# A change to a kernel

A Trainium2 kernel in Tile. Each change is traced through the code before it is run; then its result is given, and at the end why.

## The inputs

From the reference program:

~~~python
D_MODEL = 1024
BATCH = 1
SEQ = 512
DEPTH = 2
GRID_W = 64
CTX_LEN = 256
N_MIXERS = 2
NORM_EPS = 1e-6
ATTN_HEADS = 16
ATTN_KV_HEADS = 4
HEAD_DIM = D_MODEL // ATTN_HEADS
ATTN_GROUP = ATTN_HEADS // ATTN_KV_HEADS
Q_WIDTH = ATTN_HEADS * HEAD_DIM
KV_WIDTH = ATTN_KV_HEADS * HEAD_DIM
QKV_WIDTH = Q_WIDTH + 2 * KV_WIDTH
AXIS_DIM = HEAD_DIM // 2
ROPE_THETA = 10000.0
Q_BLOCK = 128
HGRN_WIDTH = D_MODEL
HGRN_EXPAND = 128
HGRN_HEADS = HGRN_WIDTH // HGRN_EXPAND
HGRN_DK = HGRN_EXPAND
HGRN_DV = HGRN_WIDTH // HGRN_HEADS
HGRN_CHUNK = 64
FFN_HIDDEN = ((8 * D_MODEL // 3 + 255) // 256) * 256
N_ATTN_LAYERS = (DEPTH + 1) // 2
N_HGRN_LAYERS = DEPTH // 2
kernel_name = 'hybrid_gqa_hgrn2_adaln_prefix_dit'
_drawn_inputs = setup_inputs
def setup_inputs(seed: int = 0) -> dict:
    key = jax.random.key(seed)
    ks = jax.random.split(key, 19)
    D = D_MODEL
    def nrm(k, shape, scale):
        return jax.random.normal(k, shape, jnp.float32) * scale
    return {
        'x': nrm(ks[0], (BATCH, SEQ, D), 1.0),
        'c': nrm(ks[1], (BATCH, D), 1.0),
        'ctx': nrm(ks[2], (BATCH, CTX_LEN, D), 1.0),
        'c_ctx': nrm(ks[3], (D,), 1.0),
        'ada_w': nrm(ks[4], (DEPTH, D, 6 * D), 0.5 * D ** -0.5),
        'ada_b': nrm(ks[5], (DEPTH, 6 * D), 0.02),
        'norm_mix_w': 1.0 + nrm(ks[6], (DEPTH, D), 0.05),
        'norm_ffn_w': 1.0 + nrm(ks[7], (DEPTH, D), 0.05),
        'attn_w_qkv': nrm(ks[8], (N_ATTN_LAYERS, D, QKV_WIDTH), D ** -0.5),
        'attn_q_norm': 1.0 + nrm(ks[9], (N_ATTN_LAYERS, HEAD_DIM), 0.05),
        'attn_k_norm': 1.0 + nrm(ks[10], (N_ATTN_LAYERS, HEAD_DIM), 0.05),
        'attn_w_o': nrm(ks[11], (N_ATTN_LAYERS, Q_WIDTH, D), Q_WIDTH ** -0.5),
        'hgrn_w_in': nrm(ks[12], (N_HGRN_LAYERS, D, 5 * HGRN_WIDTH), D ** -0.5),
        'hgrn_lb_logits': nrm(ks[13], (DEPTH, HGRN_WIDTH), 0.5),
        'hgrn_out_norm': 1.0 + nrm(ks[14], (N_HGRN_LAYERS, HGRN_WIDTH), 0.05),
        'hgrn_w_o': nrm(ks[15], (N_HGRN_LAYERS, HGRN_WIDTH, D), HGRN_WIDTH ** -0.5),
        'ffn_w_in': nrm(ks[16], (DEPTH, D, 2 * FFN_HIDDEN), D ** -0.5),
        'ffn_w_out': nrm(ks[17], (DEPTH, FFN_HIDDEN, D), FFN_HIDDEN ** -0.5),
        'final_norm_w': 1.0 + nrm(ks[18], (D,), 0.05),
    }
def setup_inputs(seed=0):
    import zlib
    import numpy as np
    out = dict(_drawn_inputs(seed))
    spreads = {}
    factors = {'ctx': 3.822,
     'norm_mix_w': 3.68,
     'attn_q_norm': 8.0,
     'attn_k_norm': 8.0,
     'hgrn_out_norm': 7.002,
     'norm_ffn_w': 3.188}
    for name, (base, spread) in spreads.items():
        noise = np.random.default_rng([zlib.crc32(name.encode()), seed]).standard_normal(out[name].shape)
        drawn = base * np.exp(spread * noise) if base else spread * noise
        out[name] = __import__('jax').numpy.asarray(drawn.astype(out[name].dtype))
    for name, factor in factors.items():
        out[name] = (out[name] * factor).astype(out[name].dtype)
    return out
~~~

## The kernel

This version passes the check below. Parts that the changes do not touch are left out, as marked.

~~~python
from contextlib import ExitStack
import concourse.bass as bass
import concourse.tile as tile
from concourse import mybir
from concourse.masks import make_identity
from concourse._compat import with_exitstack
F32 = mybir.dt.float32
F32R = mybir.dt.float32r
U8 = mybir.dt.uint8
AF = mybir.ActivationFunctionType
ALU = mybir.AluOpType
AX = mybir.AxisListType
PSUM = bass.MemoryType.PSUM
P = 128
D = 1024
KT = D // P
NL = 512
NC = 256
T = NL + NC
NT = T // P
NLT = NL // P
EPS = 1e-6
HEADS = 16
KVH = 4
HD = 64
HID = 2816
GH = 8
# ... lines 28 to 51 left out
):
    nc = tc.nc
    PE, DVE, ACT, POOL = nc.tensor, nc.vector, nc.scalar, nc.gpsimd
# ... lines 55 to 58 left out
    ring = pool("ring")
# ... lines 60 to 64 left out
    def s2(name):
        if "s2" in psums:
            return psums["s2"].tile([P, 1024], F32, tag="s2", bufs=3, name=name)
        return psums["pool"].tile([P, 1024], F32, tag="s2", bufs=psums["bufs"]["s2"], name=name)
    def bank(name):
        return psums["pool"].tile([P, 512], F32, tag="b", bufs=psums["bufs"]["b"], name=name)
    def tbank(name):
        return psums["pool"].tile([P, 512], F32, tag="t", bufs=psums["bufs"]["t"], name=name)
    def split(hi, lo, src, eng=None, hi_eng=None):
        if hi_eng is None:
# ... lines 75 to 81 stand in the diff
            n *= s
        def get(kind, dt, bufs):
            t = ring.tile([P, 1024], dt, tag=kind, bufs=bufs, name=f"{kind}_{name}")
            t = t[:, :n]
            if len(shape) == 3:
                t = t.rearrange("p (a b) -> p a b", a=shape[1])
            return t
        raw, hi, lo = get("raw", F32, 4), get("whi", F32R, 3), get("wlo", F32R, 3)
        dma(raw, src)
        split(hi, lo, raw, eng, hi_eng)
        return hi, lo
    def mm3(ps, ahi, alo, bhi, blo, first, last, onto=False):
        kw = dict(skip_group_check=True) if onto else {}
        PE.matmul(ps, ahi, bhi, start=first, stop=False, **kw)
        PE.matmul(ps, ahi, blo, start=False, stop=False, **kw)
        PE.matmul(ps, alo, bhi, start=False, stop=last, **kw)
    pin = tc.keep_in_program_order
    class Fill:
        def __init__(self):
            self.gens = []
        def add(self, gen):
            self.gens.append(gen)
        def step(self, n=1):
            while n > 0 and self.gens:
                try:
                    next(self.gens[0])
                    n -= 1
                except StopIteration:
                    self.gens.pop(0)
        def run(self, budget):
            self.credit = getattr(self, "credit", 0.0) + budget
            while self.credit > 0 and self.gens:
                try:
                    self.credit -= next(self.gens[0]) or 1.0
                except StopIteration:
                    self.gens.pop(0)
        def drain(self):
            self.credit = 0.0
            while self.gens:
                self.step(1)
    pes = psum_pool(s2=3, b=2)
    ident = cst.tile([P, P], F32, name="ident")
    make_identity(nc, ident)
    ones = cst.tile([P, P], F32, name="ones")
    POOL.memset(ones, 1.0)
    epst = cst.tile([P, 1], F32, name="epst")
    POOL.memset(epst, EPS)
    mhalf = cst.tile([P, 1], F32, name="mhalf")
    POOL.memset(mhalf, -0.5)
    fold = cst.tile([P, 32], F32, name="fold")
    POOL.tensor_tensor(fold, ident[:, 0:32], ident[:, 32:64], op=ALU.add)
    for i in (64, 96):
        POOL.tensor_tensor(fold, fold, ident[:, i : i + 32], op=ALU.add)
# ... lines 135 to 145 left out
    def ada_mm(pa, mv, k):
        for j, m in enumerate(mv):
            PE.matmul(pa[32 * j : 32 * (j + 1)], cpad[:, k], m, start=(k == 0), stop=(k == KT - 1))
    def ada_put(pa, rows, dst, bias, nch, nk):
# ... lines 150 to 152 left out
        pt = bank("pta")
        for i in range(0, n, P):
            PE.transpose(pt[:, i : i + w], rows[0:w, i : i + P], ident[0:w, 0:w])
        cols = pt[:, 0:n].rearrange("p (c k r) -> p c k r", c=nch, r=32)[:, :, :, 0:2]
        DVE.tensor_tensor(dst, cols, bias.unsqueeze(3).to_broadcast([P, nch, nk, 2]), op=ALU.add)
# ... lines 158 to 160 left out
    def ada_chunk(ch, pa, rows, load):
        pa = (bank("pa") if pa is None else pa)[:, 0:256]
        for k in range(KT):
# ... lines 164 to 167 left out
            yield
        ada_put(pa, rows(), modc[0][:, ch : ch + 1], ada_bias(0, ch, 1), 1, KT)
    def ada_acc(layer, ch, nv, fp, wide):
        part = fp.tile([P, 2, 32], F32, tag="adpart", name=f"adpart{layer}{ch}")
        two = []
        def load(hf, k):
            src = ada_w[layer, :, ch * D + hf * 512 : ch * D + (hf + 1) * 512]
            if not wide:
                raw = fp.tile([P, 512], F32, tag="adraw", bufs=3, name=f"adw{layer}{ch}{hf}{k}")
                dma(raw, src[k * P : (k + 1) * P])
                return raw
            if k % 2 == 0:
                two.append(ring_raw(f"adw{layer}{ch}{hf}{k}"))
                dma(two[-1].rearrange("p (k n) -> p k n", k=2),
                    src[k * P : (k + 2) * P].rearrange("(k p) n -> p k n", p=P))
            return two[-1][:, (k % 2) * 512 : (k % 2) * 512 + 512]
        for hf in range(2):
            accs = [acc_n[:, 0:512] if wide else
                    fp.tile([P, 512], F32, tag=f"adacc{v}", name=f"adacc{layer}{ch}{hf}{v}") for v in range(nv)]
            ahead = 2 if wide else 3
            raws = [load(hf, i) for i in range(ahead)]
            for k in range(KT):
                raw = raws.pop(0)
                for v, a in enumerate(accs):
# ... lines 192 to 196 left out
                    if v == nv - 1 and k + ahead < KT:
                        raws.append(load(hf, k + ahead))
                    yield
            for v, a in enumerate(accs):
                name = f"adt{layer}{ch}{hf}{v}"
                turned = ring_raw(name)[:, 0:512] if wide else fp.tile([P, 512], F32, tag="sw", bufs=2, name=name)
                pin(DVE.transpose(turned, a))
                DVE.tensor_reduce(part[:, v, 16 * hf : 16 * hf + 16], turned.rearrange("p (j r) -> p j r", r=32),
                                  op=ALU.add, axis=AX.X)
                yield
        for _ in range(5):
            yield
        pc = bank(f"adc{layer}{ch}")
        mv = part[:, 0:nv].rearrange("p v (k j) -> p j k v", j=4)
        for j in range(4):
            PE.matmul(pc[32 * j : 32 * (j + 1), 0 : KT * nv], fold, mv[:, j], start=True, stop=True)
        DVE.tensor_tensor(
            modc[layer][:, ch, :, 0:nv], pc[:, 0 : KT * nv].rearrange("p (k v) -> p k v", v=nv),
            cols1[:, 32 + layer * 48 + ch * 8 :][:, 0:KT].unsqueeze(2).to_broadcast([P, KT, nv]), op=ALU.add,
        )
    def ring_raw(name):
        return ring.tile([P, 1024], F32, tag="raw", bufs=4, name=name)
    def sumsq_add(acc, sqp, h, k, first, eng=None, tag="sq", bufs=2, width=T):
        if first:
            ACT.activation(acc, h, AF.Square)
        else:
            sq = sqp.tile([P, width], F32, tag=tag, bufs=bufs, name=f"sq{k}")
            sq = sq[:, : h.shape[1]]
            ACT.activation(sq, h, AF.Square)
            (eng or DVE).tensor_tensor(acc, acc, sq, op=ALU.add)
    def rstd_cols(pl, acc, n, tag="rc", late=False):
        nt = n // P
        pc = bank("ssq")
        for t in range(nt):
            m = PE.matmul(pc[:, 2 * t : 2 * t + 2], acc[:, t * P : (t + 1) * P], ones[:, 0:2], start=True, stop=True)
# ... lines 232 to 244 stand in the diff
                          op0=ALU.mult, op1=ALU.add)
        POOL.tensor_tensor(rc, rc, mhalf.to_broadcast([P, nt]), op=ALU.pow)
        return rc
    def rstd_psum(dg, rc, n, late=False):
        nt = n // P
        dg = dg[:, 0:n].rearrange("p (t q) -> p t q", q=P)
        DVE.tensor_tensor(dg, ident.unsqueeze(1).to_broadcast([P, nt, P]), rc.unsqueeze(2).to_broadcast([P, nt, P]),
                          op=ALU.mult)
        ps = bank("rstd")[:, 0:n]
        for t in range(nt):
            m = PE.matmul(ps[:, t * P : (t + 1) * P], ones, dg[:, t], start=True, stop=True)
# ... lines 256 to 258 left out
    def modulate(es_pool, hs, rst, which, layer, hn_hi, hn_lo, spans):
# ... lines 260 to 262 left out
        DVE.scalar_tensor_tensor(
            a_c, modc[layer][:, csc], 1.0, nwv.unsqueeze(2).to_broadcast([P, KT, 2]),
            op0=ALU.add, op1=ALU.mult,
        )
        for v, a, e in spans:
            for k in range(KT):
                tmp = es_pool(f"mtmp{v}{k}")[:, : e - a]
                h, l, sh = hn_hi[k][:, a:e], hn_lo[k][:, a:e], mcol(layer, csh, k, v)
                DVE.scalar_tensor_tensor(tmp, hs[k][:, a:e], a_c[:, k, v : v + 1], rst[v], op0=ALU.mult, op1=ALU.mult)
                ACT.activation(h, tmp, AF.Identity, bias=sh)
                if k % 2 == 0:
                    DVE.scalar_tensor_tensor(l, tmp, sh, h.bitcast(F32), op0=ALU.add, op1=ALU.subtract)
                else:
                    ACT.activation(tmp, tmp, AF.Identity, bias=sh)
                    POOL.tensor_tensor(l, tmp, h.bitcast(F32), op=ALU.subtract)
            yield
    SP2 = [(0, 0, NL), (1, NL, T)]
    HALVES = [[[(0, 0, 384)], [(0, 384, NL), (1, NL, T)]], [[(0, 0, 256)], [(0, 256, NL)]]]
    SPH = [(0, 0, NL // 2), (0, NL // 2, NL)]
    def hn_tiles(pl):
        hi = [pl.tile([P, T], F32R, name=f"hnh{k}") for k in range(KT)]
        lo = [pl.tile([P, T], F32R, name=f"hnl{k}") for k in range(KT)]
        return hi, lo
# ... lines 286 to 297 left out
    def row_tile(n, parts, name):
        rt = stp.tile([n, P], F32, name=name)
        at = 0
        for src in parts:
            dma(rt[at : at + src.shape[0]], src)
            at += src.shape[0]
# ... lines 304 to 308 left out
    for t in range(NT):
        xx = xx_tile(f"xx{t}")
        dma(xx, x[0, t * P : (t + 1) * P, :] if t < NLT else ctx_in[0, (t - NLT) * P : (t - NLT + 1) * P, :])
        xt.append(xx)
    rows1 = row_tile(P, [r.rearrange("l (k p) -> (l k) p", p=P) for r in (norm_mix_w, norm_ffn_w, ada_b)], "rows1")
    warm = bank("warm")
    for _ in range(WARM):
        PE.matmul(warm[:, 0:P], ident, ones, start=True, stop=True)
    pr = bank("prc")
    PE.transpose(pr[:, 0:16], rowsc, ident[0:16, 0:16])
# ... lines 319 to 322 left out
    for t in range(NT):
        r = rs0[:, t : t + 1]
        ACT.activation(junk, xt[t], AF.Square, accum_out=r)
        POOL.tensor_scalar(r, r, 1.0 / D, EPS, op0=ALU.mult, op1=ALU.add)
        POOL.tensor_tensor(r, r, mhalf, op=ALU.pow)
        DVE.tensor_scalar(xt[t], xt[t], r, None, op0=ALU.mult)
    pr = bank("pr1")
    PE.transpose(pr[:, 0:P], rows1, ident)
# ... lines 331 to 334 left out
    for n in ADA_GROUPS:
        groups.append((len(groups), sum(g_[2] for g_ in groups), n))
    def ada_group(gi, k0, n):
        wid = 2 * n * P
        per = 1024 // wid
        pa = bank(f"pa{gi}")[:, 0 : max(P, wid // 4)]
        for kk in range(0, KT, per):
# ... lines 342 to 351 left out
            yield
# ... lines 353 to 360 left out
    for g_ in groups:
# ... lines 362 to 366 left out
        ps = s2(f"ptx{k}")
# ... lines 368 to 379 left out
    def kv_load(k0, n):
        src = attn_w_qkv[0, k0 * P : (k0 + n) * P, 1024:1536].rearrange("(a p) n -> p a n", p=P)
        return load_split(src, [P, n, 512], f"wkv{k0}")
    def kv_group(w, k0, n, fill):
        whi, wlo = w
# ... lines 385 to 423 left out
    for nm, wsrc, sc in (("k", attn_k_norm, 1.0), ("q", attn_q_norm, HD ** -0.5)):
# ... lines 425 to 429 left out
        sw = qst.tile([P, NLT, HD], F32, name=f"sw{nm}")
        POOL.tensor_tensor(cw, ropec, w.unsqueeze(1).to_broadcast([P, NLT, HD]), op=ALU.mult)
# ... lines 432 to 441 left out
    def qk_norm_rope(src, tp, nm, eng=POOL):
        w, cw, sw = tabs[nm]
        def tmp(tag, bufs=1):
            tt = qst.tile([P, 512], F32, tag=tag, bufs=bufs, name=tag)
            return tt.rearrange("p (t h d) -> p t h d", t=2, d=HD)
        sq = tmp("qrot", 2)
        ACT.activation(sq, src, AF.Square)
        sst = qst.tile([P, 3, 8], F32, tag="ss", bufs=2, name="ss")
        ss, sr, sa = sst[:, 0], sst[:, 1], sst[:, 2]
# ... lines 451 to 454 left out
        DVE.tensor_tensor(sa, sr, sr, op=ALU.mult)
        DVE.tensor_tensor(sa, sa, ss, op=ALU.mult)
        DVE.tensor_scalar(sa, sa, -0.5, 1.5, op0=ALU.mult, op1=ALU.add)
        DVE.tensor_tensor(ss, sr, sa, op=ALU.mult)
# ... lines 459 to 478 left out
        DVE.tensor_tensor(r, r, sn, op=ALU.add)
# ... lines 480 to 486 left out
    def k_first(tp):
# ... lines 488 to 493 left out
        def second():
            kds = [kd[:, :, g].rearrange("p t a d -> p t (a d)") for g in range(KVH)]
            kds += [kl[:, :, 2 * i : 2 * i + 2].rearrange("p t a d -> p t (a d)") for i in range(KVH // 2)]
            cs = slice(tp * 256, tp * 256 + 256)
            for i in range(0, len(kds), 2):
                pt = bank("ptk")
# ... lines 500 to 513 left out
    def q_first(g, tp, ps):
        eng = DVE if g == KVH - 1 and tp == 2 else POOL
# ... lines 516 to 519 left out
        def second():
            for tt in range(2):
                pt = bank("ptq")
# ... lines 523 to 536 left out
    def first(fn, *args):
# ... lines 538 to 541 left out
    for g in range(KVH):
        ws = []
        for i in range(2):
            src = attn_w_qkv[0, 512 * i : 512 * (i + 1), g * 256 : (g + 1) * 256].rearrange("(k p) n -> p k n", p=P)
# ... lines 546 to 566 left out
        ps = s2("sc")
# ... lines 568 to 582 left out
    hT = [hpool.tile([P, T], F32, name=f"hT{k}") for k in range(KT)]
# ... lines 584 to 602 left out
        ps = early.pop((h, t), None)
# ... lines 604 to 613 left out
    def probs_t(h, t, pf, pth, ptl):
        keys = key_tiles(t)
        qs = slice((t % 2) * P, (t % 2) * P + P)
        for i0 in range(0, len(keys), 3):
            n = min(3, len(keys) - i0)
            pt = tbank("pt")
# ... lines 620 to 623 left out
    def pv_prod(h, qg, pth, ptl, ofp):
# ... lines 625 to 628 left out
        po = bank("po")
# ... lines 630 to 635 left out
    def wo_gen(g, oh, ol):
        wo = [load_split(attn_w_o[0, k * P : (k + 1) * P, :], [P, D], f"wo{k}", POOL) for k in (2 * g, 2 * g + 1)]
        for _ in range(2):
            yield
        for o in range(KT):
            osl = slice(o * P, (o + 1) * P)
# ... lines 642 to 648 left out
    fill, pfill = Fill(), Fill()
# ... lines 650 to 665 left out
            ofps[h // 2] = ap_.tile([P, T], F32, tag="sq", bufs=2, name="ofp")
# ... lines 667 to 694 left out
    fill.drain()
    att.close()
    vvs.close()
    acc_n = pool("accn").tile([P, T], F32, name="acc_n")
# ... lines 699 to 701 left out
    def open_x(layer):
        xps["es"] = ctx.enter_context(ExitStack())
        xps["pool"] = pool(f"psumx{layer}", xps["es"], space=PSUM)
    def xbank(name):
        return xps["pool"].tile([P, 512], F32, tag="x", bufs=6, name=name)
    open_x(0)
    def wo_last():
        (ws, prs), = lasts
        for half in HALVES[0]:
            a0, e0 = half[0][1], half[-1][2]
            banks = {}
            def wos(o, i):
                if o not in banks:
                    banks[o] = xbank("wos")
                osl = slice(o * P, (o + 1) * P)
# ... lines 717 to 730 left out
    class Output:
        def __init__(self, fp):
            self.fp, self.turns, self.ob = fp, [], None
        def row(self, o, a, e):
# ... lines 735 to 738 left out
            def turn():
                pt = xbank("fin")
# ... lines 741 to 747 left out
        def store(self, a, e):
# ... lines 749 to 751 left out
            rc = rstd_cols(self.fp, acc_n[:, a:e], e - a)
# ... lines 753 to 759 left out
    def ffn(layer, only_lat, pre, begin, tail=None):
        n = NL if only_lat else T
        H = n // 2
# ... lines 763 to 766 left out
        fp = pool(f"ffn{layer}", es)
        def operand(m, slot=None):
            p_ = fp if layer or m in ("t1", "t3") else hnp
            if layer and m in ("b11", "b21"):
                if not wide_op:
                    wide_op.append(p_.tile([P, 4, 4, H], F32R, tag="xw", name="xw"))
# ... lines 773 to 782 left out
        fill = Fill()
        def ctile(tag, bufs):
            return fp.tile([P, H], F32, tag=tag, bufs=bufs, name=tag)
# ... lines 786 to 792 left out
        def load_next(which=loads):
            key, w, src = which.pop(0)
            if which is loads:
                raw = ring.tile([P, 1024], F32, tag="raw", bufs=4, name=f"raw_{key}")[:, :w]
# ... lines 797 to 800 left out
        def pair_src(j, i):
            c0 = i * HID + j * P
# ... lines 803 to 807 left out
            return [ring.tile([P, 1024], F32R, tag=t, bufs=3, name=f"{t}_w") for t in ("whi", "wlo")]
# ... lines 809 to 830 left out
        def plain(ps, j, i, k, h, first, last):
            hi, lo = w0[j, i]
# ... lines 833 to 848 left out
        def xsplit(m, i, src, eng=DVE):
# ... lines 850 to 854 left out
        def prod(ps, g, m, first):
            hi, lo = g
# ... lines 857 to 894 left out
        def m7(j, g):
# ... lines 896 to 898 left out
            for h, (c, y) in enumerate(((st["c21"], st["Z"]), (st["c22"], st["Y"]))):
                DVE.tensor_tensor(c, c, st["X"], op=ALU.subtract)
                DVE.tensor_tensor(y, c, y, op=ALU.mult)
                hs = slice(h * H, h * H + H)
                split(gh[j][:, hs], gl[j][:, hs], y)
        def fo_mm(p_, g, ps, a, e, jjs):
            j0, nj = parts[p_]
            hi, lo = g
# ... lines 907 to 914 left out
        held = []
# ... lines 916 to 940 left out
        def fo(p_, o, g):
# ... lines 942 to 948 left out
            if p_ == len(parts) - 1:
                held.append((o, g))
                runs = [(o, g, spans[0])]
# ... lines 952 to 975 left out
        def pair_units(j, units):
            sw = []
# ... lines 978 to 980 left out
            def sums():
                sw.append(fp.tile([P, 512], F32, tag="sw", bufs=2, name=f"sw{j}"))
# ... lines 983 to 1022 left out
        at = 0
# ... lines 1024 to 1033 left out
        tiles = {}
        nsplit = [0]
        def split_next():
            u = units[nsplit[0]]
            ti, off = u["at"] // 2, (u["at"] % 2) * 512
            if u["own"]:
                ti, off = u["own"]
                if ti not in tiles and layer:
                    tiles[ti] = [fp.tile([P, 640], F32R, tag=f"fo{c}", bufs=2, name=f"fo{c}") for c in "hl"]
                elif ti not in tiles:
                    tiles[ti] = [fp.tile([P, 3 * 512], F32R, tag=f"x{ti}{c}", name=f"fo{ti}{c}") for c in "hl"]
# ... lines 1045 to 1047 left out
            split(g[0], g[1], u["src"]())
# ... lines 1049 to 1057 left out
        def split_ahead(i):
            while nsplit[0] < len(units) and units[nsplit[0]]["at"] // 2 <= units[i]["at"] // 2 + 2:
                split_next()
        rc, rst = {}, {}
        def start_attention():
            for _ in range(4):
# ... lines 1064 to 1066 left out
            for h in range(2):
                hs = slice(h * H, (h + 1) * H)
                for o in range(KT):
                    next(pre)
                    sumsq_add(acc_n[:, hs], fp, hT[o][:, hs], o, o == 0, DVE if o % 2 else POOL, tag="sw", bufs=2, width=512)
                    if h == 1 and o == 1:
                        rc[0] = rstd_cols(fp, acc_n[:, 0:H], H, "rc0")
                    if h == 1 and o == 3:
                        rst[0] = rstd_psum(ctile("c22", 2), rc[0], H)
                    if h == 1 and o >= 5:
                        xhalf(o - 5, 0)
            for _ in pre:
                pass
            late_pool.append(pool(f"ffn{layer}g", es, side="right"))
            ps0 = [{}, {}]
            for k in range(KT):
                if k >= 3:
                    xhalf(k, 0)
                if k == 0:
                    rc[1] = rstd_cols(fp, acc_n[:, H:n], H, "rc1")
                if k == 5:
                    rst[1] = rstd_psum(ctile("c22", 2), rc[1], H)
# ... lines 1089 to 1099 left out
            for _ in range(4):
# ... lines 1101 to 1111 left out
            for i in range(4):
                b11, b12, b21, b22 = blocks(i)
                pin(POOL.tensor_tensor(b11, b11, b12, op=ALU.subtract))
                xsplit("t1", i, b11)
            for i in range(4):
                b11, b12, b21, b22 = blocks(i)
                pin(POOL.tensor_tensor(b12, b22, b12, op=ALU.subtract))
            for i in range(4):
                b11, b12, b21, b22 = blocks(i)
                pin(DVE.scalar_tensor_tensor(b22, b11, -1.0, b22, op0=ALU.mult, op1=ALU.subtract))
            plain_hidden(0, 1, *ps0)
            for i in range(4):
                b11, b12, b21, b22 = blocks(i)
                pin(DVE.scalar_tensor_tensor(b21, b22, -1.0, b21, op0=ALU.mult, op1=ALU.subtract))
# ... lines 1126 to 1128 left out
            for i in range(4):
                xsplit("t3", i, x[i][:, H:n])
            hidden_tiles(1)
            for i in range(2):
                for k in range(KT):
                    plain(ps1[i], 1, i, k, 1, k == 0, k == KT - 1)
                if i == 0:
                    plain_hidden(1, 0, *ps1)
            split_ahead(0)
            plain_hidden(1, 1, *ps1)
        def start_recurrence():
            for _ in range(4):
# ... lines 1141 to 1151 stand in the diff
                        plain_split(1, i // 7)
                    if h == 1 and i == 2:
# ... lines 1154 to 1160 stand in the diff
            for k in range(KT):
                if k >= 4:
                    xhalf(k, 0)
                if k == 2:
                    rst[1] = rstd_psum(ctile("c22", 2), rc[1], H)
                if k >= 5:
                    xhalf(order[k - 5], 1)
                for j in range(2):
                    for i in range(2):
                        plain(ps[j][i], j, i, k, 0, k == 0, k == KT - 1)
            for _ in range(2):
# ... lines 1172 to 1175 left out
            for i_, k in enumerate(order):
# ... lines 1177 to 1186 left out
            for i in range(4):
                b11, b12, b21, b22 = blocks(i)
                pin(POOL.tensor_tensor(b11, b11, b12, op=ALU.subtract))
            for i in range(4):
                b11, b12, b21, b22 = blocks(i)
                pin(POOL.tensor_tensor(b12, b22, b12, op=ALU.subtract))
            for i in range(2):
                for k in range(KT):
                    plain(ps[1][i], 1, i, k, 1, k == 0, k == KT - 1)
                if i == 0:
                    plain_hidden(0, 1, *ps[0])
                    for i_ in range(4):
                        xsplit("t1", i_, x[i_][:, 0:H])
            for _ in range(2):
                load_next()
            for i in range(4):
                b11, b12, b21, b22 = blocks(i)
                pin(DVE.scalar_tensor_tensor(b22, b11, -1.0, b22, op0=ALU.mult, op1=ALU.subtract))
            for i in range(2):
# ... lines 1206 to 1208 left out
                if i == 0:
                    plain_hidden(1, 1, *ps[1])
                    for i_ in range(4):
                        xsplit("t3", i_, x[i_][:, H:n], POOL)
                    for i_ in range(4):
                        b11, b12, b21, b22 = blocks(i_)
                        pin(DVE.scalar_tensor_tensor(b21, b22, -1.0, b21, op0=ALU.mult, op1=ALU.subtract))
            for _ in range(2):
                load_next()
            for _ in range(2):
# ... lines 1219 to 1223 left out
        if begin is not None:
            begin(fill, fp)
        out = Output(fp) if layer else None
        for i, u in enumerate(units):
            u["pe"](u["g"])
            if i < 2:
                m, cs = (("t2", slice(H, n)), ("t4", slice(0, H)))[i]
                xops[m] = operand(m)
                for k in range(4):
                    xsplit(m, k, x[4 + k][:, cs])
            split_ahead(min(i + 1, len(units) - 1))
            fill.step(u["steps"])
        fill.drain()
        if layer:
            out.end()
        es.close()
    def ada_ffn(layer, ch, fp, wide=False):
        nv = 2 if layer == 0 or ch < 2 else 1
        yield from ada_acc(layer, ch, nv, fp, wide)
# ... lines 1243 to 1245 left out
    lbt = cst.tile([P, 6, GH], F32, name="lbt")
    lb, oml, noml = lbt[:, 3], lbt[:, 4], lbt[:, 5]
    def lower_bounds():
        DVE.tensor_tensor(lbt[:, 0], lbl[:, 0], lbl[:, 1], op=ALU.max)
        for l in range(2):
            DVE.tensor_tensor(lbt[:, 1 + l], lbl[:, l], lbt[:, 0], op=ALU.subtract)
# ... lines 1252 to 1256 left out
        DVE.tensor_tensor(lb, lbt[:, 1], lbt[:, 2], op=ALU.add)
        DVE.tensor_tensor(lb, lb, lbt[:, 1], op=ALU.subtract)
        DVE.tensor_scalar(oml, lb, -1.0, 1.0, op0=ALU.mult, op1=ALU.add)
        DVE.tensor_scalar(noml, oml, -1.0, None, op0=ALU.mult)
    def ada_mix(fill, fp):
        lower_bounds()
        for ch in (0, 1, 2, 3, 5):
            fill.add(ada_ffn(1, ch, fp))
    rst1 = [None, None]
    hg = ExitStack()
    def norm_tail(fp, o):
        if o == 2:
            rst1.append(rstd_cols(fp, acc_n[:, :NL], NL))
        elif o == 4:
            rst1[0] = rstd_psum(fp.tile([P, T], F32, tag="g8", bufs=1, name="dg"), rst1.pop(), NL)
    hnp = pool("hnp", hg)
    ffn(0, False, wo_last(), ada_mix, tail=norm_tail)
    xps["es"].close()
    s2es = ctx.enter_context(ExitStack())
    psums["s2"] = pool("psums2", s2es, space=PSUM)
    hop = pool("hgrno", side="right")
    hp = pool("hgrn", hg)
    hi, lo = [], []
    for m in ("b11", "b21", "t4", "b22"):
        for c, ts in (("h", hi), ("l", lo)):
            t2 = hnp.tile([P, 2, T], F32R, tag=f"x{m}{c}", name=f"hn{m}{c}")
            ts += [t2[:, 0], t2[:, 1]]
    def ctx_rstd():
        rc = rstd_cols(hp, acc_n[:, NL:T], NC, late=True)
        yield
        rst1[1] = rstd_psum(hp.tile([P, NL], F32, tag="A", bufs=2, name="dg"), rc, NC, late=True)
        yield
    turns = [0]
    mts = [hnp.tile([P, 2, T], F32, tag=f"xt2{c}", name=f"mt{c}") for c in "hl"]
    def mtmp(name):
        i = turns[0] % 4
        turns[0] += 1
        return mts[i % 2][:, i // 2]
    mods = modulate(mtmp, hT, rst1, "mix", 1, hi, lo, SP2)
    next(mods)
    masks = hp.tile([P, 7, P], U8, name="masks")
    mraw = hp.tile([P, 7, P], F32, tag="S", name="mraw")
    dma(mraw, scan_masks)
# ... lines 1300 to 1309 stand in the diff
                mm3(ps[:, 0:256], hi[k][:, ts_], lo[k][:, ts_], wh[:, k % 4], wl[:, k % 4], k == 0, k == KT - 1)
            evac(t, ps[:, 0:256])
            yield 2.6
    def trans_proj(c0, ps, spans, name):
        wh, wl = w_in(c0, P, 0, KT, name)
        for _, a, e in spans:
            for k in range(KT):
                mm3(ps[:, a:e], wh[:, k], wl[:, k], hi[k][:, a:e], lo[k][:, a:e], k == 0, k == KT - 1)
                if k % 4 == 3 and not (k == KT - 1 and e == spans[-1][2]):
                    yield (e - a) / 197.0
    def lvl(ap, b):
        return ap.rearrange("p (a h b) -> p a h b", h=2, b=b)
    hv = {}
    def pair_proj(pr_):
        v2 = hnp.tile([P, NT, 256], F32, tag=f"xt2{'hl'[pr_ % 2]}", name="v2")
        sg2 = hp.tile([P, NLT, 256], F32, tag="sg2", bufs=1, name="sg2")
        hv["v", pr_], hv["g", pr_] = v2, sg2
        yield from token_proj(4 * D + pr_ * 256, NT, f"hv{pr_}", lambda t, ps: ACT.copy(v2[:, t], ps))
    def gate_proj(pr_):
        sg2 = hv["g", pr_]
        yield from token_proj(D + pr_ * 256, NLT, f"hg{pr_}",
                              lambda t, ps: ACT.activation(sg2[:, t], ps, AF.Sigmoid))
    def head_proj(h):
        qps = s2("hq")
        yield from trans_proj(h * P, qps, SP2[:1], f"hq{h}")
        head_q(h, qps)
        yield 2.6
        for d in range(2):
            zps = s2("hz")
            yield from trans_proj((2 + d) * D + h * P, zps, SP2, f"hz{h}{d}")
            head_z(h, d, zps)
            yield 1.3
    def head_q(h, qps):
        q = hp.tile([P, NL], F32, tag="q", bufs=2, name="q")
        ACT.copy(q, qps[:, 0:NL])
        FB = hp.tile([P, 2, T], F32, tag="FB", name="FB")
        KD = hp.tile([P, 2, T], F32, tag="KD", bufs=2, name="KD")
        QD = hp.tile([P, 2, NL], F32, tag="QD", bufs=2, name="QD")
        hv["x", h] = (q, FB, KD, QD)
    def head_z(h, d, zps):
# ... lines 1350 to 1357 stand in the diff
        pss = [s2("h0") for _ in range(3)]
        order = [[(0, 0), (1, 0)], [(1, 1), (2, 0)], [(2, 1)]]
        ctx = ctx_rstd()
        for n_, step in enumerate(order):
            for k in range(KT):
                if n_ == 0 and k in (2, 4):
                    next(ctx)
                if n_ == 0 and k == 4:
                    for _ in mods:
                        pass
                for i, sp in step:
                    _, a, e = SP2[sp]
                    mm3(pss[i][:, a:e], ws[i][0][:, k], ws[i][1][:, k], hi[k][:, a:e], lo[k][:, a:e],
                        k == 0, k == KT - 1)
# ... lines 1372 to 1378 stand in the diff
        kfb = hp.tile([P, NL], F32, tag="kfb", name="kfb")
        DVE.tensor_tensor(kfb, KD[:, 0, 0:NL], KD[:, 1, 0:NL], op=ALU.add)
        A = hp.tile([P, NL], F32, tag="A", bufs=2, name="A")
        ps = bank("lv")
        for ck in range(NLT):
            cs = slice(ck * P, (ck + 1) * P)
            PE.matmul(ps[:, cs], kfb[:, cs], q[:, cs], start=True, stop=True)
        ACT.copy(A, ps)
        yield
        tot = FB
        QDf = QD.rearrange("p d t -> p (d t)")
        for li, b in enumerate(LEVELS):
            kc = hp.tile([P, NL], F32, tag="kc", bufs=2, name="kc")
            for half in range(2):
                ACT.copy(lvl(kc, b)[:, :, half], lvl(KD[:, half, 0:NL], b)[:, :, half])
            ps = bank("lv")
            for ck in range(NLT):
                cs = slice(ck * P, (ck + 1) * P)
                base = NL + ck * P
                one = QDf[:, base : base + 1]
                dims = [[2 * b, P // (2 * b)], [b - NL, 2]]
                if b > 1:
                    dims.append([1, b])
                mv = bass.AP(tensor=one.tensor, offset=one.offset, ap=[list(one.ap[0])] + dims)
                PE.matmul(ps[:, cs], kc[:, cs], mv, start=True, stop=True)
            t2 = tot.rearrange("p d (a h) -> p d a h", h=2)
            def scale(eng, dst, half, d, src_half):
                n = dst.shape[1] // (2 * b)
                view = lvl(dst, b)[:, :, half]
                f = t2[:, d, 0:n, src_half].unsqueeze(2).to_broadcast([P, n, b])
                eng.tensor_tensor(view, view, f, op=ALU.mult)
            scale(POOL, KD[:, 0], 0, 0, 1)
            scale(POOL, KD[:, 1], 1, 1, 0)
            scale(DVE, QD[:, 0], 1, 0, 0)
            scale(DVE, QD[:, 1], 0, 1, 1)
            nt = hp.tile([P, 2, T // (2 * b)], F32, tag=f"tot{2 * b}", name=f"tot{2 * b}")
            DVE.tensor_tensor(nt, t2[:, :, :, 0], t2[:, :, :, 1], op=ALU.mult)
            DVE.copy_predicated(
                A.rearrange("p (c t) -> p c t", t=P),
                masks[:, li].unsqueeze(1).to_broadcast([P, NLT, P]),
                ps.rearrange("p (c t) -> p c t", t=P),
            )
            tot = nt
            yield
        order = {0: [4, 5, 0, 1, 2], 1: [5, 4, 3, 2, 1]}
        S = hp.tile([P, 2, NLT, P], F32, tag="S", name="S")
        KtT = hp.tile([P, 10, P], F32, tag="KtT", name="KtT")
        seq = [(d, ck) for d in range(2) for ck in order[d]]
        for i0 in range(0, 10, 4):
            part = seq[i0 : i0 + 4]
            pt = bank("ktp")
            for i, (d, ck) in enumerate(part):
                PE.transpose(pt[:, i * P : (i + 1) * P], KD[:, d, ck * P : (ck + 1) * P], ident)
            ACT.copy(KtT[:, i0 : i0 + len(part)], pt[:, : len(part) * P].rearrange("p (c t) -> p c t", t=P))
        yield
        for d in range(2):
            lat = [0, 1, 2, 3] if d == 0 else [3, 2, 1, 0]
            pus = []
            for i, ck in enumerate(order[d]):
                if i % 4 == 0:
                    pu = bank("pu")
                pus.append(pu[:, (i % 4) * P : (i % 4 + 1) * P])
                PE.matmul(pus[i], KtT[:, d * 5 + i], v2[:, ck, dsl], start=True, stop=True)
            prev = hp.tile([P, P], F32, tag="s0", bufs=2, name="s0")
            ACT.copy(prev, pus[0])
            for i, ck in enumerate(order[d][1:], 1):
                dst = S[:, d, lat[i - 1]]
                DVE.scalar_tensor_tensor(dst, prev, tot[:, d, ck : ck + 1], pus[i], op0=ALU.mult, op1=ALU.add)
                prev = dst
            yield
        po = bank("ho")
        for ck in range(NLT):
            cs = slice(ck * P, (ck + 1) * P)
            PE.matmul(po[:, cs], A[:, cs], v2[:, ck, dsl], start=True, stop=False)
# ... lines 1453 to 1478 stand in the diff
        if pr_ == GH // 2 - 2:
            for k in (GH - 2, GH - 1):
                hv["w", k] = ring_raw(f"raw_hwo{k}")
                dma(hv["w", k], hgrn_w_o[0, k * P : (k + 1) * P, :])
# ... lines 1483 to 1489 stand in the diff
            yield 1.3
    def hgrn_wo_last():
        ks = (GH - 2, GH - 1)
        wo = []
        for k in ks:
# ... lines 1495 to 1512 stand in the diff
                for i in todo:
                    mm3(ps, wo[i][0][:, osl], wo[i][1][:, osl], os_[i][0][:, a:e], os_[i][1][:, a:e],
                        i == 0, i == 1, True)
                residual(o, ps, 1, 2, 0, a, e)
                yield o
    NSTEP = 14
    first_head()
    fill = Fill()
    fill.add(pair_proj(0))
    fill.drain()
    pin(DVE.tensor_copy(masks, mraw))
    afill = Fill()
    afill.add(ada_ffn(1, 4, hp, True))
    tail = None
# ... lines 1527 to 1532 stand in the diff
            if h >= 2:
                budget += 10.4
        else:
# ... lines 1536 to 1542 stand in the diff
            next(cur)
            fill.run(budget / (NSTEP - 2))
            if h and i % 3 == 1:
                afill.step(1)
            if i == 2 and tail is not None:
                for _ in tail:
                    pass
                tail = None
                if h % 2 == 0:
                    fill.add(wo_pair(h // 2 - 1))
# ... lines 1553 to 1559 stand in the diff
        next(sa)
        fill.run(TAIL_BUDGET[0])
        if i == 0:
# ... lines 1563 to 1584 stand in the diff
_OUTS = [((1, 512, 1024), 'float32')]
def _tables():
    import numpy as np
    f = np.float32
    pos = np.arange(NL)
    inv = (f(10000.0) ** (-(np.arange(16, dtype=f) * f(2.0) / f(32)))).astype(f)
    ar = (pos // 64).astype(f)[:, None] * inv
    ac = (pos % 64).astype(f)[:, None] * inv
    cr, sr, cc, sc = np.cos(ar), np.sin(ar), np.cos(ac), np.sin(ac)
    cos = np.concatenate([cr, cr, cc, cc], axis=1).astype(f)
    sin = np.concatenate([-sr, sr, -sc, sc], axis=1).astype(f)
# ... lines 1596 to 1598 left out
    masks = np.stack(ms, axis=1).astype(f)
    return {"rope_cos": cos, "rope_sin": sin, "scan_masks": np.ascontiguousarray(masks)}
def kernel(**inputs):
# ... lines 1602 to 1608 left out
    every = [(n, _np.ascontiguousarray(inputs[n])) for n in _INS] + list(_tables().items())
    for name, a in every:
        arrays[f"in_{name}_dram"] = a
        args.append(nc.dram_tensor(f"in_{name}_dram", a.shape, _mybir.dt.from_np(a.dtype), kind="ExternalInput").ap())
    for i, (shape, dtype) in enumerate(_OUTS):
        dt = _mybir.dt.from_np(_np.dtype(dtype))
        args.append(nc.dram_tensor(f"out_{i}_dram", shape, dt, kind="ExternalOutput").ap())
# ... lines 1616 to 1620 left out
~~~

## The check

Each version is built for the chip and then run in the instruction-level simulator with its race detector on. The run must end, and the outputs must be finite and agree with the reference within bounds. A version can fail by a data race, a semaphore race, a deadlock, NaN or inf, wrong values, a read of memory that it has not written, or a refusal by the build. The simulator fills memory that was never written with NaN and refuses most reads of bytes that still belong to an earlier tile. Tile gives a tile its slot at its first write; tiles of one tag take their slots in the order in which the code first writes them, while other ready work may be reordered; a deadlock over slots is found when the kernel is built. The race detector takes semaphore waits and drains, with what follows from them, as order. Queue order serves between TensorE's matmuls and transposes, except in the row-tile case below; on another engine it does not order a compute instruction's write after an earlier compute instruction's read, whatever the distance. It also counts as data races, when nothing orders them, two engines on one PSUM bank and 32-partition quadrant, reads included; two matmuls from different row tiles of one tiling mode into one bank and quadrant; and two Pool instructions in which different Q7 cores both read or both write the same 16 partitions, the cores being counted from each operand's start partition. A wait on an engine's compute instruction covers its earlier compute instructions. Most reads of SBUF or PSUM bytes last written under another tensor's name are refused, padding included.

## Change 1, to the kernel above

~~~diff
--- before.py
+++ after.py
@@ -75,7 +75,7 @@
             ACT.copy(hi, src)
         else:
             hi_eng.tensor_copy(hi, src)
-        (eng or DVE).tensor_tensor(lo, src, hi.bitcast(F32), op=ALU.subtract)
+        return (eng or DVE).tensor_tensor(lo, src, hi.bitcast(F32), op=ALU.subtract)
     def load_split(src, shape, name, eng=None, hi_eng=None):
         n = 1
         for s in shape[1:]:
@@ -232,13 +232,6 @@
             if late:
                 pin(m)
         return rstd_of(pl, pc, nt, tag)
-    def sumsq_cols(pc, sqp, h, first, last):
-        nt = h.shape[1] // P
-        sq = sqp.tile([P, 512], F32, tag="sw", bufs=2, name="sq")[:, : nt * P]
-        ACT.activation(sq, h, AF.Square)
-        for t in range(nt):
-            PE.matmul(pc[:, 2 * t : 2 * t + 2], sq[:, t * P : (t + 1) * P], ones[:, 0:2],
-                      start=first and t == 0, stop=last, skip_group_check=True)
     def rstd_of(pl, pc, nt, tag="rc"):
         rc = pl.tile([P, NT], F32, tag=tag, name="rc")[:, :nt]
         DVE.tensor_scalar(rc, pc[:, 0 : 2 * nt].rearrange("p (t v) -> p t v", v=2)[:, :, 0], 1.0 / D, EPS,
@@ -1141,11 +1134,10 @@
                 load_next()
             order = [0, 4, 1, 5, 2, 6, 3, 7]
             for h in range(2):
-                pc = None
+                hs = slice(h * H, (h + 1) * H)
                 for i in range(KT):
                     o = next(pre)
-                    pc = pc or bank("ssq")
-                    sumsq_cols(pc, fp, hT[o][:, h * H : (h + 1) * H], i == 0, i == KT - 1)
+                    sumsq_add(acc_n[:, hs], fp, hT[o][:, hs], o, i == 0, DVE if i % 2 else POOL, tag="sw", bufs=2, width=512)
                     if h == 0 and i % 2 == 0 and i < 4:
                         plain_split(0, i // 2)
                     if h == 0 and i in (5, 7):
@@ -1154,7 +1146,7 @@
                         rst[0] = rstd_psum(ctile("c22", 2), rc[0], H)
                     if h == 1 and i >= 4:
                         xhalf(i - 4, 0)
-                rc[h] = rstd_of(fp, pc, H // P, f"rc{h}")
+                rc[h] = rstd_cols(fp, acc_n[:, hs], H, f"rc{h}")
             for _ in pre:
                 pass
             ps = [[{}, {}] for _ in range(nplain)]
@@ -1300,10 +1292,13 @@
     def w_in(c0, n, k0, nk, name, eng=None):
         src = hgrn_w_in[0, k0 * P : (k0 + nk) * P, c0 : c0 + n].rearrange("(k p) n -> p k n", p=P)
         return load_split(src, [P, nk, n], name, eng)
+    single = []
+    def fbank(name):
+        return xbank(name) if single else s2(name)
     def token_proj(c0, ntok, name, evac):
         ws = [w_in(c0, 256, 4 * i, 4, f"{name}{i}") for i in range(2)]
         for t in range(ntok):
-            ps = s2(name)
+            ps = fbank(name)
             ts_ = slice(t * P, (t + 1) * P)
             for k in range(KT):
                 wh, wl = ws[k // 4]
@@ -1350,8 +1345,8 @@
         q, FB, KD, QD = hv["x", h]
         sg = hp.tile([P, T], F32, tag="sq", bufs=2, name="sgz")
         ACT.activation(sg, zps[:, :T], AF.Sigmoid)
-        POOL.tensor_scalar(FB[:, d], sg, oml[:, h : h + 1], lb[:, h : h + 1], op0=ALU.mult, op1=ALU.add)
-        POOL.tensor_scalar(KD[:, d], sg, noml[:, h : h + 1], oml[:, h : h + 1], op0=ALU.mult, op1=ALU.add)
+        ACT.activation(FB[:, d], sg, AF.Identity, scale=oml[:, h : h + 1], bias=lb[:, h : h + 1])
+        ACT.activation(KD[:, d], sg, AF.Identity, scale=noml[:, h : h + 1], bias=oml[:, h : h + 1])
         DVE.tensor_tensor(QD[:, d], q, FB[:, d, 0:NL], op=ALU.mult)
     def first_head():
         ws = [w_in(c0, P, 0, KT, f"h0{c0}", POOL if c0 else None) for c0 in (0, 2 * D, 3 * D)]
@@ -1372,7 +1367,7 @@
         head_q(0, pss[0])
         for d in range(2):
             head_z(0, d, pss[1 + d])
-    def scan_head(h):
+    def scan_head(h, bank=bank):
         q, FB, KD, QD = hv.pop(("x", h))
         v2, sg2 = hv["v", h // 2], hv["g", h // 2]
         dsl = slice((h % 2) * P, (h % 2) * P + P)
@@ -1453,26 +1448,36 @@
             PE.matmul(po[:, cs], QD[:, 0, cs], S[:, 0, ck], start=False, stop=False)
             PE.matmul(po[:, cs], QD[:, 1, cs], S[:, 1, ck], start=False, stop=True)
         sq = hp.tile([P, NL], F32, tag="kfb", name="osq")
-        ACT.activation(sq, po, AF.Square)
         ss = hp.tile([P, NLT], F32, tag="oss", bufs=2, name="oss")
-        DVE.tensor_reduce(ss, sq.rearrange("p (c d) -> p c d", d=P), op=ALU.add, axis=AX.X)
-        POOL.tensor_scalar(ss, ss, 1.0 / P, EPS, op0=ALU.mult, op1=ALU.add)
-        POOL.tensor_tensor(ss, ss, mhalf.to_broadcast([P, NLT]), op=ALU.pow)
         on = hp.tile([P, NLT, P], F32, tag="on", name="on")
-        DVE.tensor_tensor(on, po.rearrange("p (c d) -> p c d", d=P),
-                          ss.unsqueeze(2).to_broadcast([P, NLT, P]), op=ALU.mult)
-        (DVE if h == GH - 1 else POOL).tensor_tensor(on, on, sg2[:, :, dsl], op=ALU.mult)
+        runs = [(0, 2), (2, NLT)] if h == GH - 1 else [(0, NLT)]
+        for c0, c1 in runs:
+            cs, sh = slice(c0 * P, c1 * P), ss[:, c0:c1]
+            ACT.activation(sq[:, cs], po[:, cs], AF.Square)
+            DVE.tensor_reduce(sh, sq[:, cs].rearrange("p (c d) -> p c d", d=P), op=ALU.add, axis=AX.X)
+            POOL.tensor_scalar(sh, sh, 1.0 / P, EPS, op0=ALU.mult, op1=ALU.add)
+            POOL.tensor_tensor(sh, sh, mhalf.to_broadcast([P, c1 - c0]), op=ALU.pow)
+            if h < GH - 2:
+                DVE.tensor_tensor(on, po.rearrange("p (c d) -> p c d", d=P),
+                                  ss.unsqueeze(2).to_broadcast([P, NLT, P]), op=ALU.mult)
+                POOL.tensor_tensor(on, on, sg2[:, :, dsl], op=ALU.mult)
+                continue
+            for ck in range(c0, c1):
+                DVE.scalar_tensor_tensor(on[:, ck], po[:, ck * P : (ck + 1) * P], ss[:, ck : ck + 1],
+                                         sg2[:, ck, dsl], op0=ALU.mult, op1=ALU.mult)
         yield
         yield
         yield
-        pt = bank("hot")
-        for ck in range(NLT):
-            PE.transpose(pt[:, ck * P : (ck + 1) * P], on[:, ck], ident)
         wcol = cols2[:, 32 + h : 33 + h]
         oth = hop.tile([P, NL], F32R, tag=f"oth{h % 2}", name="oth")
         otl = hop.tile([P, NL], F32R, tag=f"otl{h % 2}", name="otl")
-        ACT.activation(oth, pt, AF.Copy, scale=wcol)
-        DVE.scalar_tensor_tensor(otl, pt, wcol, oth.bitcast(F32), op0=ALU.mult, op1=ALU.subtract)
+        for c0, c1 in runs:
+            cs = slice(c0 * P, c1 * P)
+            pt = bank("hot")[:, cs]
+            for i, ck in enumerate(range(c0, c1)):
+                PE.transpose(pt[:, i * P : (i + 1) * P], on[:, ck], ident)
+            ACT.activation(oth[:, cs], pt, AF.Copy, scale=wcol)
+            DVE.scalar_tensor_tensor(otl[:, cs], pt, wcol, oth[:, cs].bitcast(F32), op0=ALU.mult, op1=ALU.subtract)
         hv["o", h] = (oth, otl)
     def wo_pair(pr_):
         wo = [load_split(hgrn_w_o[0, k * P : (k + 1) * P, :], [P, D], f"hwo{k}") for k in (2 * pr_, 2 * pr_ + 1)]
@@ -1483,7 +1488,7 @@
         os_ = [hv.pop(("o", 2 * pr_ + i)) for i in range(2)]
         for (_, a, e), o in [(s_, o) for s_ in SP2[:1] for o in range(KT)]:
             osl = slice(o * P, (o + 1) * P)
-            ps = s2("hwo")[:, 0 : e - a]
+            ps = fbank("hwo")[:, 0 : e - a]
             for i in range(2):
                 mm3(ps, wo[i][0][:, osl], wo[i][1][:, osl], os_[i][0][:, a:e], os_[i][1][:, a:e], i == 0, i == 1)
             residual(o, ps, 1, 2, 0, a, e)
@@ -1495,18 +1500,24 @@
             t = [ring.tile([P, 1024], F32R, tag=tag, bufs=3, name=f"{tag}_hwo{k}") for tag in ("whi", "wlo")]
             split(t[0], t[1], hv.pop(("w", k)))
             wo.append(t)
+        banks = []
+        def first_rows(h):
+            oh, ol = hv["o", GH - 2]
+            a, e = h * (NL // 2), (h + 1) * (NL // 2)
+            for o in range(6):
+                osl = slice(o * P, (o + 1) * P)
+                if h == 0:
+                    banks.append(xbank("hwo"))
+                mm3(banks[o][:, a:e], wo[0][0][:, osl], wo[0][1][:, osl], oh[:, a:e], ol[:, a:e], True, False, True)
+        first_rows(0)
+        yield None
         os_ = [hv.pop(("o", k)) for k in ks]
-        banks = []
-        for o in range(6):
-            banks.append(xbank("hwo"))
-            osl = slice(o * P, (o + 1) * P)
-            mm3(banks[o], wo[0][0][:, osl], wo[0][1][:, osl], os_[0][0], os_[0][1], True, False, True)
         for h, (_, a, e) in enumerate(SPH):
             both = bank("hwo") if h == 0 else None
             for o in range(KT):
                 osl = slice(o * P, (o + 1) * P)
                 if o < 6:
-                    ps, todo = banks[o][:, a:e], (1,)
+                    ps, todo = banks[o][:, a:e], (1,) if h == 0 else (0, 1)
                 else:
                     both = both or xbank("hwo")
                     ps, todo = both[:, (o - 6) * 256 : (o - 6) * 256 + 256], (0, 1)
@@ -1527,6 +1538,8 @@
     for h in range(GH - 2):
         fill = Fill()
         budget = 20.8
+        if h == 0:
+            fill.add(head_proj(1))
         if h % 2 == 0:
             fill.add(gate_proj(h // 2))
             budget += 10.4
@@ -1536,7 +1549,7 @@
             fill.add(head_proj(h + 1))
             fill.add(pair_proj(h // 2 + 1))
             budget += 15.6
-        if h % 2 == 0:
+        if h % 2 == 0 and h:
             fill.add(head_proj(h + 1))
         cur = scan_head(h)
         for i in range(NSTEP - 2):
@@ -1553,7 +1566,7 @@
         fill.drain()
         tail = cur
     afill.drain()
-    sa, sb = scan_head(GH - 2), scan_head(GH - 1)
+    sa, sb = scan_head(GH - 2), scan_head(GH - 1, xbank)
     fill = Fill()
     fill.add(head_proj(GH - 1))
     for i in range(2):
@@ -1563,22 +1576,23 @@
             for _ in tail:
                 pass
     fill.drain()
+    s2es.close()
+    open_x(1)
+    single.append(True)
     fill.add(gate_proj(GH // 2 - 1))
     fill.add(wo_pair(GH // 2 - 2))
     next(sa)
-    live = [sb, sa]
-    while live:
-        for g_ in list(live):
-            try:
-                next(g_)
-            except StopIteration:
-                live.remove(g_)
+    for i in range(NSTEP - 2):
+        next(sb)
+        next(sa, None)
         fill.run(TAIL_BUDGET[1])
     fill.drain()
+    wlast = hgrn_wo_last()
+    next(wlast)
+    for _ in sb:
+        pass
     hg.close()
-    s2es.close()
-    open_x(1)
-    ffn(1, True, hgrn_wo_last(), None)
+    ffn(1, True, wlast, None)
 _INS = ['x', 'c', 'ctx', 'c_ctx', 'ada_w', 'ada_b', 'norm_mix_w', 'norm_ffn_w', 'attn_w_qkv',
         'attn_q_norm', 'attn_k_norm', 'attn_w_o', 'hgrn_w_in', 'hgrn_lb_logits', 'hgrn_out_norm',
         'hgrn_w_o', 'ffn_w_in', 'ffn_w_out', 'final_norm_w']
~~~

### Trace

1. Hunks in order.
 - `split` returns its last instruction.
 - `sumsq_cols` is removed.
 - `start_recurrence` sums squares into `acc_n[:, hs]` with tag "sw", then calls `rstd_cols`.
 - `fbank` picks `xbank` (tag "x", bufs=6) once `single` is non-empty, else `s2`. `token_proj` and `wo_pair` use it.
 - `head_z` builds FB and KD on ACT instead of POOL.
 - `scan_head` takes a `bank` parameter. For heads GH-2 and GH-1 the output norm is fused, and for GH-1 it is cut into two runs, as are that head's transposes.
 - `hgrn_wo_last` gains `first_rows(0)` and `yield None` before it pops `os_`.
 - In the head loop, `head_proj(1)` goes ahead of `gate_proj(0)`.
 - The tail passes `xbank` to `sb`, closes `s2es` and opens the x pool earlier, and steps `wlast` before `sb` ends.

2. `split`: the return value only adds a result, and the callers shown drop it. This closes at once.

3. Does the new sum of squares start from clean bytes? In layer 1, n = 512 and H = 256, so `hs` is 0:256 and then 256:512. At i = 0, `sumsq_add` runs `ACT.activation(acc, h, AF.Square)`, which overwrites. From i = 1 on it adds `sq[:, :256]` from a [P, 512] "sw" tile that was just written. The wide `ada_acc` also uses `acc_n[:, 0:512]`, but `afill.drain()` comes earlier in code and the tile's dependencies are tracked. `rstd_cols` makes 2 matmuls on slices of 128 columns, within 256. `ctx_rstd` reads `acc_n[:, NL:T]` in `first_head`, long before. No fault here.

4. Are the ACT operands in `head_z` legal? ACTIVATE computes func(scale * in + bias), and the Trainium skill's ScalarE page allows a [128,1] pointer for each of scale and bias. `oml`, `noml` and `lb` are SBUF columns written in `lower_bounds`. The values equal the old affine forms.

5. Is `sg2` complete when `scan_head(0)` reads it, now that `head_proj(1)` goes first? The yields of `scan_head` are 1, then the levels (taken as 7, since `masks` is [P, 7, P]), then 1, 2 and 3, which makes 14 = NSTEP. The norm is traced on the 12th `next`, which is i = 11, after 11 calls of `fill.run`.
 - Each budget is 31.2/12 = 2.6, so the credit is 28.6.
 - `head_proj(1)` costs 5 × 512/197 + 2 × 256/197 + 2.6 + 2 × 1.3 = 15.594 + 5.2 = 20.794.
 - Three tokens of `gate_proj` bring the use to 28.594.
 - Credit of about 0.006 is left, and `while self.credit > 0` therefore runs the fourth token as well.
 All four token tiles are traced before the read. The margin is thin, but it closes.

6. Fused norm: `DVE.scalar_tensor_tensor(on[:, ck], po[...], ss[:, ck : ck + 1], sg2[:, ck, dsl], ...)` has one PSUM tensor input and one SBUF tensor input, with a pointer scalar in SBUF. The PSUM page's limit of one PSUM tensor input for VectorE is kept. For h = 7 the runs are (0,2) and (2,4), which cover all of `ss`, `sq` and `on`. For h = 6 there is one run, (0,4).

7. Does anything still use `s2` after `s2es.close()`? `head_proj(GH - 1)` is drained just above it. After that only `token_proj` and `wo_pair` run, through `fbank`, and `single` is set by then. PSUM holds 6 banks of "x" and 2 of "b", which is 8.

8. Where do the two scans stand when `wlast` is stepped? `sa` gets 2 calls in `for i in range(2)`, 1 after the pool change and 12 in the loop, 15 in all. It has 14 yields, so the 15th call ends it and sets `hv["o", GH - 2]`, which `first_rows` reads. `sb` gets 12 calls: it stops at the first of its three bare yields, with its output norm done and its transposes not yet traced.

9. Are there enough "x" slots from here? `next(wlast)` runs `first_rows(0)`. For o = 0 to 5, `banks.append(xbank("hwo"))` is followed by `mm3(banks[o][:, a:e], ..., True, False, True)`. That is six tiles of tag "x", each first written, and `bufs=6` fills all six slots. Older "x" tiles (`hv`, `hg`, `hwo` of `wo_pair`, `lv`, `ho` and others) have their last readers earlier, so these six can all get slots.
 `yield None` then returns, and `for _ in sb: pass` runs the rest of `scan_head(GH - 1, xbank)`. There the parameter shadows the outer function: `pt = bank("hot")[:, cs]` is `xbank("hot")`, the seventh "x" tile, written by `PE.transpose(pt[:, i * P : ...], on[:, ck], ident)`. The second run asks for an eighth.

10. Can one of the six be released before "hot" is written? The later accessors of `banks[0]` are the `mm3` calls after `os_ = [hv.pop(("o", k)) for k in ks]`, with `todo = (1,)` for h = 0 and `(0, 1)` for h = 1, and the `residual` reads. With i = 1 they read `os_[1]`, which is `oth`/`otl` of head GH-1. Those are written by `ACT.activation(oth[:, cs], pt, ...)` and `DVE.scalar_tensor_tensor(otl[:, cs], pt, ...)`, out of the very "hot" tile that has no slot. All six banks depend on it in the same way.
 So "hot" waits for a release of an "hwo" tile, that release waits for matmuls on `oth`, and `oth` waits for "hot". Tiles of one tag take their first writes in code order, so the scheduler cannot place "hot" ahead of the six. The two "b" banks do not help, since `bank` here is `xbank`. The cycle does not depend on timing.

11. Remaining place: columns 256:512 of `banks[o]` start with start=True at h = 1, which clears the written bits of the whole bank. The group in 0:256 is already complete by then, and its `residual` read is traced earlier on the same tile, so the numbers would survive.

12. Weighing: the sums, operands and gate order hold. The slot cycle on tag "x" between `first_rows(0)` and the "hot" tiles of head GH-1 is present on every schedule and is met while the kernel is built. The forecast is a deadlock over PSUM slots.

Verdict before the run: it deadlocks (chance of passing: 4 in 100).

### Result

The version deadlocked.

~~~text
DeadlockException: Deadlock detected!
Tile whi_w_14966 (needed by I-14968, InstTensorCopy from kernel.py::75) is waiting for a slot of tag 'whi' of pool 'ring' (bufs=3); all of that tag's slots are held by whi_hwo6_14853, whi_hwo7_14857, whi_w_14923.
Tile hot_14887 (needed by I-14888, InstMatmult from kernel.py::1478) is waiting for a slot of tag 'x' of pool 'psumx1' (bufs=6); all of that tag's slots are held by hwo_14861, hwo_14865, hwo_14869, hwo_14873, hwo_14877, hwo_14881.
Tile raw_('w', 2, 1)_15249 (needed by I-15250, InstDMACopy from kernel.py::792) is waiting for a slot of tag 'raw' of pool 'ring' (bufs=4); all of that tag's slots are held by raw_('w', 0, 1)_14911, raw_('w', 1, 0)_14913, raw_('w', 1, 1)_14915, raw_('w', 2, 0)_15247.
If the tiles on a line above must be live at the same time, raise bufs= for their tag or give some of them another tag.
  line 1630, in kernel: with _tile.TileContext(nc) as tc:
~~~

## Trying a fix

Steps 9 and 10 hold: `hot_14887` of tag 'x' finds the six slots of `psumx1` under `hwo_14861` to `hwo_14881`. The `whi` and `raw` lines follow from that stall. The repair draws head GH-1's "hot" tiles from the outer "b" tag.

~~~diff
--- before.py
+++ after.py
@@ -1368,5 +1368,5 @@
         for d in range(2):
             head_z(0, d, pss[1 + d])
-    def scan_head(h, bank=bank):
+    def scan_head(h, bank=bank, turn_bank=bank):
         q, FB, KD, QD = hv.pop(("x", h))
         v2, sg2 = hv["v", h // 2], hv["g", h // 2]
@@ -1474,5 +1474,5 @@
         for c0, c1 in runs:
             cs = slice(c0 * P, c1 * P)
-            pt = bank("hot")[:, cs]
+            pt = turn_bank("hot")[:, cs]
             for i, ck in enumerate(range(c0, c1)):
                 PE.transpose(pt[:, i * P : (i + 1) * P], on[:, ck], ident)
~~~

Both "hot" tiles of head GH-1 fit the two "b" banks, which head GH-2 has finished with, so `oth` and `otl` get written and the six "hwo" banks can complete. The h == 0 `both` tile takes a "b" slot only after a "hot" reader ends. `whi_hwo6` and `whi_hwo7` then free the ring. PSUM stays at eight banks. What remains is a race or value fault hidden behind the build stop. Chance of passing: 88 in 100.

The patched version passed the check.

The run confirms that moving only "hot" to tag "b" ends the deadlock, and with it the `whi` and `raw` stalls; the patched version was not run on a chip. It cures the fault. It gives up head GH-1's "hot" tiles in "x": both now take "b" slots before `both` can. Passing no `xbank` to `sb` is another place to mend, which no run tried. "Steps 9 and 10 hold" is too wide: step 9 counts `hv` among the "x" tiles, but those came from `s2`. No run tested the other hunks alone.

## Why change 1 failed

Tiles of one tag are first written in code order, so a tile whose data must come before any release of that tag needs a slot of its own. The rule comes from the check's slot rule and the six buffers of `xbank`. In the kernel before the change, "hot" came from `bank`, tag "b", and `scan_head` had ended before `hgrn_wo_last` took its six banks.

On a chip. The build stops while the instructions are being ordered, so no program exists and nothing reaches a chip.

The trace in hindsight. The cause was reached, and steps 9 and 10 decided it. One detail of step 9 is false: it lists `hv` among the older "x" tiles, but every `pair_proj` is drained before `single.append(True)`, so those tiles come from `s2`; the count of six live `hwo` tiles does not rest on it. Recounted: `sa` gets 2 + 1 + 12 = 15 calls and `sb` 12; step 5's use is 20.794 + 7.8 = 28.594 against 28.6. Steps 5 and 8 rest on seven levels, taken from the shape of `masks`, since `LEVELS` is left out. The trace did not foresee the `whi` and `raw` lines. The patched version's pass fits steps 5 and 11, whose lines it leaves unchanged.

To carry over. When a change hands a generator another tile allocator and also moves long-lived tiles of that tag ahead of the generator's last part, count the live tiles against `bufs` and ask whether any can be released before the generator's next tile. Check every call that a shadowing parameter captures.
